# A change to a kernel

A Trainium2 kernel in Tile. Each change is traced through the code before it is run; then its result is given, and at the end why.

## The inputs

From the reference program:

~~~python
D_MODEL = 1024
BATCH = 1
SEQ = 512
DEPTH = 1
GRID_W = 64
CTX_LEN = 256
HEAD_DIM = 64
ATT_W = D_MODEL // 2
NA_HEADS = ATT_W // HEAD_DIM
NA_ROWS_MAX = 8
NA_COLS = 16
NA_QCOLS = 16
SG_W = D_MODEL // 4
SG_GROUPS = 4
SG_CHUNK = 128
CV_W = D_MODEL // 4
CV_GROUPS = 4
CV_KERNEL = 31
MIX_W = ATT_W + SG_W + CV_W
N_IN = 3 * ATT_W + 2 * SG_W + 2 * CV_W
D_FF = 256 * ((8 * D_MODEL // 3 + 255) // 256)
FFN_KERNEL = 3
EPS = 1e-6
NEG_INF = -1e30
ATT_HEADS = 8
ATT_WIDTH = ATT_HEADS * HEAD_DIM
CONV_GROUPS = 8
CONV_WIDTH = D_MODEL - ATT_WIDTH
CONV_K = 3
FFN_CONV_K = 3
D_FF_2 = 2816
Q_BLOCK = 128
RMS_EPS = 1e-6
IN_COLS = 3 * ATT_WIDTH + 3 * CONV_WIDTH + 2 * D_MODEL
IN_SPLITS = (ATT_WIDTH, 2 * ATT_WIDTH, 3 * ATT_WIDTH,
             3 * ATT_WIDTH + CONV_WIDTH, 3 * ATT_WIDTH + 2 * CONV_WIDTH,
             3 * ATT_WIDTH + 3 * CONV_WIDTH, 3 * ATT_WIDTH + 3 * CONV_WIDTH + D_MODEL)
_drawn_inputs = setup_inputs
def setup_inputs(seed=0):
    out = dict(first_inputs(seed))
    for name, value in second_inputs(seed + 1).items():
        if name != "x":
            out[name + "_2"] = value
    return out
def setup_inputs(seed=0):
    import zlib
    import numpy as np
    out = dict(_drawn_inputs(seed))
    spreads = {}
    factors = {'norm1_g': 2.992,
     'na_rpb': 4.91,
     'sg_norm_g': 6.116,
     'sg_norm_b': 8.0,
     'sg_b': 3.152,
     'cv_b': 8.0,
     'cv_norm_g': 18.297,
     'cv_norm_b': 40.027,
     'ffn_conv_b': 21.477,
     'norm2_g': 6.006}
    for name, (base, spread) in spreads.items():
        noise = np.random.default_rng([zlib.crc32(name.encode()), seed]).standard_normal(out[name].shape)
        drawn = base * np.exp(spread * noise) if base else spread * noise
        out[name] = __import__('jax').numpy.asarray(drawn.astype(out[name].dtype))
    for name, factor in factors.items():
        out[name] = (out[name] * factor).astype(out[name].dtype)
    return out
~~~

## The kernel

This version passes the check below. Parts that the changes do not touch are left out, as marked.

~~~python
import math
from contextlib import ExitStack
import numpy as np
import concourse.bass as bass
import concourse.tile as tile
from concourse import mybir
from concourse._compat import with_exitstack
F32 = mybir.dt.float32
F32R = mybir.dt.float32r
AF = mybir.ActivationFunctionType
ALU = mybir.AluOpType
AX = mybir.AxisListType
P = 128
T = 512
D = 1024
KD = D // P
CTX = 256
NEG = -1e30
EPS = 1e-6
FF = 2816
KF = FF // P
ATT_W = 512
KEY0 = (0, 64, 192, 256)
PAT = (0, 1, 1, 2)
def _chan(v):
    v = np.asarray(v)
    return np.ascontiguousarray(v.reshape(-1, P).T)
_PARAMS = {}
def _param_table():
    at, out = 0, {}
    for name, n in (
        ("ada_b", 48), ("norm1_g", 8), ("norm2_g", 8), ("final_norm_g", 8),
        ("cv_b", 2), ("cv_norm_g", 2), ("cv_norm_b", 2), ("cv_w", 62), ("ffn_conv_w", 66),
        ("ffn_conv_b", 22), ("norm_mix_pre_2", 8), ("norm_mix_post_2", 8), ("norm_ffn_pre_2", 8),
        ("norm_ffn_post_2", 8), ("conv_mix_w_2", 12), ("conv_ffn_w_2", 132),
    ):
        out[name] = (at, n)
        at += n
    return out, at
PCOL, NPCOL = _param_table()
def _bias_index():
    qc, qr = np.arange(16)[:, None], np.arange(8)[None, :]
    kc, kr = np.arange(32)[:, None], np.arange(8)[None, :]
    out = np.empty((P, 3, 256), np.int64)
    for pat, (b, a) in enumerate(((0, 0), (1, 8), (3, 32))):
        qcol = (16 * b + qc + 0 * qr).reshape(-1)
        qrow = (0 * qc + qr).reshape(-1)
        kcol = (a + kc + 0 * kr).reshape(-1)
        krow = (0 * kc + kr).reshape(-1)
        start = np.clip(qcol - 8, 0, 48)[:, None]
        inside = (kcol[None] >= start) & (kcol[None] < start + 16)
        r = krow[None] - qrow[:, None] + 7
        c = kcol[None] - qcol[:, None] + 15
        out[:, pat] = np.where(inside, r * 31 + np.clip(c, 0, 30), 15 * 31)
    return out
def layout(inputs):
    g = {k: np.asarray(v) for k, v in inputs.items()}
    f32 = np.float32
    parts = []
    for name, (_, n) in PCOL.items():
        a = g[name]
        if name in ("cv_w", "ffn_conv_w", "conv_mix_w_2", "conv_ffn_w_2"):
            a = a[0]
            parts.append(a.reshape(a.shape[0], -1, P).transpose(2, 1, 0).reshape(P, n))
        else:
            parts.append(_chan(a.reshape(-1)))
    out = {"params": np.concatenate(parts, 1)}
    sgb = g["sg_b"][0]
    out["rows"] = np.concatenate(
        [
            np.broadcast_to(g["sg_norm_g"].reshape(1, 256), (P, 256)),
            np.broadcast_to(g["sg_norm_b"].reshape(1, 256), (P, 256)),
            np.repeat(sgb[0:2], 64, axis=0),
            np.repeat(sgb[2:4], 64, axis=0),
        ],
        1,
    )
    out["sg_wT"] = g["sg_w"][0].transpose(2, 0, 1).reshape(P, 512)
    rpb = np.concatenate([g["na_rpb"][0].reshape(8, -1), np.full((8, 1), NEG, f32)], 1)
    out["rpb"] = rpb[:, _bias_index()]
    out["ada_wT"] = g["ada_w"][0].T
    out["c_rows"] = np.concatenate([g["c"].reshape(1, D), g["c_ctx"].reshape(1, D)], 1)
    out["xT"] = g["x"][0].T
    out["xTc"] = g["x"][0].reshape(8, 64, D).transpose(2, 1, 0).reshape(D, T)
    out["ctxT"] = g["ctx"][0].T
    for name in ("w_in", "w_out", "ffn_w_up", "ffn_w_down", "w_in_2", "w_att_branch_2",
                 "w_conv_branch_2", "w_out_2", "w_up_2", "w_down_2"):
        out[name] = g[name][0]
    return {k: np.ascontiguousarray(v) for k, v in out.items()}
NSLOT = 75
AHEAD = 2
HALF = (slice(0, 256), slice(256, 512))
@with_exitstack
def program(ctx: ExitStack, tc: tile.TileContext, A, outT):
    nc = tc.nc
    V, S, G, PE = nc.vector, nc.scalar, nc.gpsimd, nc.tensor
    def pool(name, bufs, space=None, stack=ctx):
        kw = {"space": space} if space else {"reuse_waits": "tile"}
        return stack.enter_context(tc.tile_pool(name=name, bufs=bufs, **kw))
    ps = pool("ps", 8, bass.MemoryType.PSUM)
    cp = pool("const", 1)
    sm = pool("small", 2)
    wraw_p, whi_p, wlo_p = pool("wraw", 3), pool("whi", 4), pool("wlo", 4)
    sl = pool("slots", NSLOT)
    ctx.enter_context(tc.manual_schedule())
    def bank(name="bank", cols=T):
        return ps.tile([P, cols], F32, tag="b", name=name, padded_shape=[P, T])
    def slot(dt=F32, name="slot", cols=T):
        t = sl.tile([P, T], dt, tag="s", name=name)
        return t if cols == T else t[:, :cols]
    def pair(name, cols=T):
        return slot(F32R, name + "_hi", cols), slot(F32R, name + "_lo", cols)
    def mm3(out, lhs, rhs, start, stop, **kw):
        PE.matmul(out, lhs[0], rhs[0], start=start, stop=False, **kw)
        PE.matmul(out, lhs[0], rhs[1], start=False, stop=False, **kw)
        PE.matmul(out, lhs[1], rhs[0], start=False, stop=stop, **kw)
    def split(hi, lo, src, scale=None, eng=None):
        if scale is None:
            S.activation(hi, src, AF.Copy)
            (eng or V).tensor_sub(lo, src, hi)
        else:
            S.activation(hi, src, AF.Copy, scale=scale)
            V.scalar_tensor_tensor(lo, src, scale, hi, op0=ALU.mult, op1=ALU.subtract)
    class Stream:
        def __init__(self):
            self.pieces, self.units, self.raw, self.got = [], [], [], []
            self.limit = 1 << 30
        def load(self, p):
            while len(self.raw) <= min(p, len(self.pieces) - 1):
                w, k0, nk, c0, ncol = self.pieces[len(self.raw)]
                raw = wraw_p.tile([P, 2048], F32, tag="wraw", name="wraw")[:, : nk * ncol]
                raw = raw.rearrange("p (k n) -> p k n", n=ncol)
                nc.sync.dma_start(raw, w[k0 * P : (k0 + nk) * P, c0 : c0 + ncol].rearrange("(k p) n -> p k n", p=P))
                self.raw.append(raw)
        def need(self, u):
            while len(self.got) <= min(max(u, min(u + AHEAD, self.limit)), len(self.units) - 1):
                p, ks, cs = self.units[len(self.got)]
                self.load(p + 2)
                src = self.raw[p][:, ks, cs]
                nk, n = src.shape[1:]
                hi = whi_p.tile([P, 1024], F32R, tag="whi", name="whi")
                lo = wlo_p.tile([P, 1024], F32R, tag="wlo", name="wlo")
                h, l = (t[:, : nk * n].rearrange("p (k n) -> p k n", n=n) for t in (hi, lo))
                S.activation(h, src, AF.Copy)
                V.tensor_sub(l, src, h)
                self.got.append((h, l))
            return self.got[u]
    ws = Stream()
    class Proj:
        def __init__(self, w, c0, nk, ncol=256, wide=False):
            self.nk, self.at = nk, {}
            first = len(ws.pieces)
            segs = [(k0, min(8, nk - k0)) for k0 in range(0, nk, 8)]
            ws.pieces += [(w, k0, n, c0, ncol) for k0, n in segs]
            if wide:
                for u in range(0, nk, 4):
                    for k in range(4):
                        self.at[0, u + k] = (len(ws.units), k, 0)
                    ws.units.append((first, slice(u, u + 4), slice(0, ncol)))
                return
            per = 2 if nk <= 4 else 1
            for m in range(0, ncol // P, per):
                for s, (k0, n) in enumerate(segs):
                    for k in range(n):
                        for q in range(per):
                            self.at[m + q, k0 + k] = (len(ws.units), k, q * P)
                    ws.units.append((first + s, slice(0, n), slice(m * P, (m + per) * P)))
        def part(self, m, k, n=P):
            u, kk, c = self.at[m, k]
            return [t[:, kk, c : c + n] for t in ws.need(u)]
    def tile_gen(pj, m, acts, b, ts=slice(0, T)):
        for k in range(pj.nk):
            mm3(b[:, ts], pj.part(m, k), [a[:, ts] for a in acts[k]], k == 0, k == pj.nk - 1)
            yield 3
    def tiles(pj, ms, acts, evac):
        for m in ms:
            b = bank()
            yield from tile_gen(pj, m, acts, b)
            evac(m, b)
            tick()
    def run(gen):
        for _ in gen:
            pass
    def take(gen, n):
        for _ in range(n):
            if next(gen, None) is None:
                return
    class Later:
        def __init__(self):
            self.todo, self.rate, self.due = [], 0.0, 0.0
        def add(self, cost, fn, *a):
            self.todo.append((cost, fn, a))
        def tick(self, part=1.0):
            self.due += self.rate * part
            while self.todo and self.due >= self.todo[0][0]:
                cost, fn, a = self.todo.pop(0)
                self.due -= cost
                fn(*a)
            if not self.todo:
                self.due = 0.0
        def rest(self):
            while self.todo:
                _, fn, a = self.todo.pop(0)
                fn(*a)
    lv, lg = Later(), Later()
    def tick(part=1.0):
        lv.tick(part)
        lg.tick(part)
    def rsqrt_col(ssq, n, pre=None):
        def col(name):
            return sm.tile([P, 4], F32, tag=name, name=name)[:, :n]
        v = col("rv")
        if pre is not None:
            V.tensor_mul(v, ssq, pre)
            V.tensor_scalar(v, v, 1.0 / D, EPS, op0=ALU.mult, op1=ALU.add)
        else:
            V.tensor_scalar(v, ssq, 1.0 / D, EPS, op0=ALU.mult, op1=ALU.add)
        s = col("rs")
        S.activation(s, v, AF.Sqrt)
        r = col("rr")
        V.reciprocal(r, s)
        t = col("rt")
        V.tensor_mul(t, r, r)
        V.tensor_mul(t, t, v)
        V.tensor_scalar(t, t, -0.5, 1.5, op0=ALU.mult, op1=ALU.add)
        o = col("ro")
        V.tensor_mul(o, r, t)
        return o
    def sqrt_table():
        S.activation(warm, ones, AF.Sqrt)
    def col_sums(parts, blocks):
        b = bank("sums", cols=len(blocks))
        for i, blk in enumerate(blocks):
            for j, a in enumerate(parts):
                PE.matmul(b[:, i : i + 1], a[:, blk * P : (blk + 1) * P], ones,
                          start=(j == 0), stop=(j == len(parts) - 1))
        return b
    def bcast(col, n):
        b = bank("bc", cols=n * P)
        for i in range(n):
            PE.matmul(b[:, i * P : (i + 1) * P], col[:, i : i + 1].to_broadcast([P, P]), ident,
                      start=True, stop=True)
        return b
    w_in, w2 = A["w_in"], A["w_in_2"]
    p_u = Proj(w_in, 1536, 8)
    p_q = [Proj(w_in, 256 * i, 8) for i in range(2)]
    p_v = [Proj(w_in, 1024 + 256 * i, 8, wide=True) for i in range(2)]
    p_k = [Proj(w_in, 512 + 256 * i, 8) for i in range(2)]
    p_out = [Proj(A["w_out"], 256 * i, 8) for i in range(4)]
    p_up = [[Proj(A["ffn_w_up"], c + 256 * j, 8) for c in (0, FF)] for j in range(KF // 2)]
    p_down = [Proj(A["ffn_w_down"], 256 * i, KF) for i in range(4)]
    p_v2 = [Proj(w2, 1024 + 256 * i, 8, wide=True) for i in range(2)]
    def qk_proj(hp):
        return Proj(w2, hp * P, 8, P), Proj(w2, 512 + hp * P, 8, P)
    p_qk = [None] * 4
    p_cv = [None] * 2
    def cv_proj(j):
        return [Proj(w2, c + 256 * j, 8) for c in (2048, 2560, 1536)]
    p_qk[0] = qk_proj(0)
    p_qk[1] = qk_proj(1)
# ... lines 261 to 263 left out
    p_cv[1] = cv_proj(1)
    p_mg = []
    for j in range(2):
        p_mg.append([
            [Proj(w2, 3072 + j * 512 + q * 256, 8) for q in range(2)],
            Proj(A["w_att_branch_2"], j * 512, 4, 512),
            [Proj(w2, 4096 + j * 512 + q * 256, 8) for q in range(2)],
            Proj(A["w_conv_branch_2"], j * 512, 4, 512),
        ])
    p_out2 = [Proj(A["w_out_2"], 256 * i, 8) for i in range(4)]
    p_up2 = [[Proj(A["w_up_2"], c + 256 * j, 8) for c in (FF, 0)] for j in range(KF // 2)]
    p_down2 = [Proj(A["w_down_2"], 256 * i, KF) for i in range(4)]
    par = cp.tile([P, NPCOL], F32, name="par")
    crow = wraw_p.tile([P, 2048], F32, tag="wraw", name="crow")
    S.dma_start(crow[0:1, :], A["c_rows"])
    S.dma_start(par, A["params"])
    def pc(name, i, n=1):
        a = PCOL[name][0]
        return par[:, a + i : a + i + n]
    xs = []
    for k in range(KD):
        t = slot(name="xs")
        nc.sync.dma_start(t, A["xTc"][k * P : (k + 1) * P, :])
        xs.append(t)
    ones = cp.tile([P, 1], F32, name="ones")
    G.memset(ones, 1.0)
    ident = cp.tile([P, P], F32, name="ident")
    G.memset(ident, 0.0)
    G.affine_select(out=ident, in_=ident, compare_op=ALU.not_equal, fill=1.0, base=0,
                    pattern=[[-1, P]], channel_multiplier=1)
    warm = cp.tile([P, 1], F32, name="warm")
    mod = cp.tile([P, 48], F32, name="mod")
    modc = cp.tile([P, 16], F32, name="modc")
    ones_row = cp.tile([1, P], F32, name="ones_row")
    G.memset(ones_row, 1.0)
    srow = []
    for i in range(4):
        b = bank("c")
        PE.matmul(b, ones_row, crow[0:1, i * T : (i + 1) * T], start=True, stop=True)
        t = slot(name="srow")
        S.activation(t, b, AF.Silu)
        srow.append(t)
    sqrt_table()
    def ada_raw(j):
        out = [slot(name="ada") for _ in range(2)]
        for q in range(2):
            nc.sync.dma_start(out[q], A["ada_wT"][j * P : (j + 1) * P, q * T : (q + 1) * T])
        return out
    def ada_part(raw, j, q, vec, dst):
        init = dst[:, j : j + 1] if q else pc("ada_b", j)
        V.tensor_tensor_reduce(slot(name="adaj"), raw[q], srow[2 * vec + q], 1.0, init,
                               op0=ALU.mult, op1=ALU.add, accum_out=dst[:, j : j + 1])
    xsum = bank("xsum", cols=4)
    for k in range(KD):
        t = slot(name="sq")
        S.activation(t, xs[k], AF.Square)
        for i in range(4):
            PE.matmul(xsum[:, i : i + 1], t[:, i * P : (i + 1) * P], ones, start=(k == 0 and i == 0),
                      stop=(k == KD - 1), skip_group_check=True)
    rxb = bcast(rsqrt_col(xsum, 4), 4)
    rxs = slot(name="rxs")
    S.activation(rxs, rxb, AF.Copy)
    gs = cp.tile([P, 8], F32, name="gs")
    h = [None] * KD
    raws = {}
    W0, NF = 1792, 6
    first = [bank(f"first{m}") for m in range(NF)]
    fw = {}
    def first_w(p):
        wr = wraw_p.tile([P, 2048], F32, tag="wraw", name="wraw")[:, : 2 * NF * P].rearrange("p (k n) -> p k n", k=2)
        nc.sync.dma_start(wr, w_in[p * 256 : (p + 1) * 256, W0 : W0 + NF * P].rearrange("(k p) n -> p k n", p=P))
        for kk in range(2):
            hi = whi_p.tile([P, 1024], F32R, tag="whi", name="whi")[:, : NF * P]
            lo = wlo_p.tile([P, 1024], F32R, tag="wlo", name="wlo")[:, : NF * P]
            fw[2 * p + kk] = hi, lo, wr[:, kk, :]
    def first_mod(k):
        for j in (KD + k, k):
            for q in range(2):
                ada_part(raws[j], j, q, 0, mod)
        V.scalar_tensor_tensor(gs[:, k : k + 1], mod[:, KD + k : KD + k + 1], 1.0, pc("norm1_g", k), op0=ALU.add, op1=ALU.mult)
    def first_h(k):
        h[k] = pair("h")
        g_, s_ = gs[:, k : k + 1], mod[:, k : k + 1]
        S.activation(h[k][0], xs[k], AF.Identity, scale=g_, bias=s_)
        S.activation(xs[k], xs[k], AF.Identity, scale=g_, bias=s_)
    def first_mm(k):
        V.tensor_sub(h[k][1], xs[k], h[k][0])
        hi, lo, _ = fw.pop(k)
        for m in range(NF):
            mm3(first[m], (hi[:, m * P : (m + 1) * P], lo[:, m * P : (m + 1) * P]), h[k], k == 0, k == KD - 1)
    for k in range(KD):
        for j in (KD + k, k):
            raws[j] = ada_raw(j)
        if k % 2 == 0:
            first_w(k // 2)
        hi, lo, wr = fw[k]
        S.activation(hi, wr, AF.Copy)
        G.tensor_sub(lo, wr, hi)
        if k < 2:
            V.tensor_mul(xs[k], xs[k], rxb)
        else:
            G.tensor_mul(xs[k], xs[k], rxs)
        first_mod(k)
        if k:
            first_mm(k - 1)
        first_h(k)
    first_mm(KD - 1)
    cs = []
    for q in range(4):
        t = slot(name="cs")
        nc.sync.dma_start(t.rearrange("p (k n) -> p k n", k=2), A["ctxT"][q * 256 : (q + 1) * 256, :].rearrange("(k p) n -> p k n", p=P))
        cs += [t[:, :CTX], t[:, CTX:]]
    rows = slot(name="rows"), slot(name="rows", cols=256)
    sgw = slot(name="sgw")
    gmean = cp.tile([P, 2], F32, name="gmean")
    G.memset(gmean, 0.0)
    G.memset(gmean[0:64, 0:1], 1.0 / 64)
    G.memset(gmean[64:128, 1:2], 1.0 / 64)
    center = cp.tile([P, P], F32, name="center")
    G.memset(center, 0.0)
    G.memset(center[0:64, 0:64], -1.0 / 64)
    G.memset(center[64:128, 64:128], -1.0 / 64)
    G.tensor_add(center, center, ident)
    cneg_r = cp.tile([P, P], F32R, name="cneg_r")
    ident_r = cp.tile([P, P], F32R, name="ident_r")
    cneg = slot(name="cneg", cols=P)
    G.memset(cneg, 0.0)
    G.affine_select(out=cneg, in_=cneg, compare_op=ALU.is_gt, fill=NEG, base=0,
                    pattern=[[-1, P]], channel_multiplier=1)
    G.tensor_scalar(ident_r, ident, 1.0, 0.0, op0=ALU.mult, op1=ALU.add)
    G.tensor_scalar(cneg_r, cneg, 1.0, 0.0, op0=ALU.mult, op1=ALU.add)
    def by_row(ap):
        return ap.rearrange("p (c r) -> p r c", r=8)
    def rows_of(ap):
        return ap.rearrange("p (r c) -> p r c", r=8)
    sig, vg, u = [None] * 2, [None] * 2, [None] * 2
    ag = [None] * 2
    cacc = slot(name="cacc", cols=CTX)
    S.activation(cacc, cs[0], AF.Square)
    for k in range(1, KD):
        csq = slot(name="sq", cols=CTX)
        S.activation(csq, cs[k], AF.Square)
        if k < KD - 1:
            G.tensor_add(cacc, cacc, csq)
    for j in range(2 * KD):
        for q in range(2):
            lv.add(0.62, ada_part, raws[j], j, q, 1, modc)
    lv.rate = 4.5
    def first_out():
        for m in range(2):
            sig[m] = slot(name="sig")
            S.activation(rows_of(sig[m]), by_row(first[4 + m]), AF.Sigmoid)
            ag[m] = slot(name="ag")
            V.tensor_mul(rows_of(ag[m]), by_row(first[2 + m]), rows_of(sig[m]))
        for m in range(2):
            vg[m] = slot(name="vg")
            S.activation(rows_of(vg[m]), by_row(first[m]), AF.Gelu_apprx_tanh)
    def evac_u(m, b):
        u[m] = slot(name="u")
        S.activation(rows_of(u[m]), by_row(b), AF.Gelu_apprx_tanh)
    qp, kp, kcp = [None] * 4, [None] * 4, [None] * 4
    def evac_q(i, b):
        qp[i] = pair("q")
        split(*qp[i], b, scale=0.125)
    first_out()
    run(tiles(p_u, (0, 1), h, evac_u))
    rcs = col_sums((cacc, csq), (0, 1))
    rc_ = rsqrt_col(rcs, 2)
    nc.sync.dma_start(rows[0], A["rows"][:, :512])
    nc.sync.dma_start(rows[1], A["rows"][:, 512:])
    nc.sync.dma_start(sgw, A["sg_wT"])
    run(tiles(p_q[0], (0,), h, lambda m, b: evac_q(m, b)))
    rcb = bcast(rc_, 2)
    rcbs = slot(name="rcbs", cols=CTX)
    S.activation(rcbs, rcb, AF.Copy)
    for k in range(KD):
        G.tensor_mul(cs[k], cs[k], rcbs)
    sgp = pair("sg")
    split(*sgp, sgw, eng=G)
    mv = sm.tile([P, 8], F32, tag="mv", name="mv", bufs=1)
    vt_ = []
    for i in range(4):
        b = bank("vgT", cols=256)
        for m in range(2):
            PE.transpose(b[:, m * P : (m + 1) * P], vg[m][:, i * P : (i + 1) * P], ident)
        g_ = slot(name="vgt", cols=256)
        S.activation(g_, b, AF.Copy)
        vt_.append(g_)
    run(tiles(p_q[0], (1,), h, lambda m, b: evac_q(m, b)))
    for i in range(4):
        st = sm.tile([P, 6], F32, tag="st", name="st")
        V.bn_stats(st, vt_[i])
        V.bn_aggr(mv[:, 2 * i : 2 * i + 2], st)
    sd = sm.tile([P, 4], F32, tag="sd", name="sd")
    V.tensor_scalar_add(sd, mv.rearrange("p (i s) -> p s i", s=2)[:, 1, :], EPS)
    S.activation(sd, sd, AF.Sqrt)
    V.reciprocal(sd, sd)
    vn = []
    for i in range(4):
        V.tensor_scalar(vt_[i], vt_[i], mv[:, 2 * i : 2 * i + 1], sd[:, i : i + 1], op0=ALU.subtract, op1=ALU.mult)
        G.tensor_mul(vt_[i], vt_[i], rows[0][:, 0:256])
        G.tensor_add(vt_[i], vt_[i], rows[0][:, 256:512])
        t = slot(F32R, "vn")
        vn.append((t[:, :256], t[:, 256:]))
    run(tiles(p_q[1], (0,), h, lambda m, b: evac_q(2 + m, b)))
    for i in range(4):
        split(*vn[i], vt_[i])
    lv.rest()
    raws.clear()
    gsc = cp.tile([P, 8], F32, name="gsc")
    V.scalar_tensor_tensor(gsc, modc[:, 8:16], 1.0, pc("norm1_g", 0, 8), op0=ALU.add, op1=ALU.mult)
    hc = []
    for k in range(KD):
        t = slot(F32R, "hc")
        hc.append((t[:, :CTX], t[:, CTX:]))
        g_, s_ = gsc[:, k : k + 1], modc[:, k : k + 1]
        S.activation(hc[k][0], cs[k], AF.Identity, scale=g_, bias=s_)
        G.tensor_scalar(cs[k], cs[k], g_, s_, op0=ALU.mult, op1=ALU.add)
        V.tensor_sub(hc[k][1], cs[k], hc[k][0])
    run(tiles(p_q[1], (1,), h, lambda m, b: evac_q(2 + m, b)))
    sgo = [slot(name="sgo") for _ in range(2)]
    def gating(pr):
        for n2 in range(2):
            b = bank("mix")
            for n in range(2):
                lhs = [vn[2 * n2 + n][q][:, pr * P : (pr + 1) * P] for q in range(2)]
                mm3(b[:, n * 256 : (n + 1) * 256], lhs, [q[:, pr * 256 : (pr + 1) * 256] for q in sgp], True, True)
            for gg in range(2):
                r = slice(64 * gg, 64 * gg + 64)
                bv = b.rearrange("p (n g q) -> p g n q", n=2, g=2)[r, gg]
                ov = sgo[pr].rearrange("p (n q) -> p n q", q=P)[r, 2 * n2 : 2 * n2 + 2]
                bb = rows[1][r, pr * P : (pr + 1) * P].unsqueeze(1).to_broadcast([64, 2, P])
                V.tensor_add(ov, bv, bb)
        G.tensor_mul(sgo[pr], sgo[pr], u[pr])
    NV = 21
    conv = []
    def tap(m, i):
        o = slice(max(0, 15 - i), min(T, T + 15 - i))
        return o, ag[m][:, o.start + i - 15 : o.stop + i - 15], pc("cv_w", m * 31 + i)
    def tap_v(m, i, acc, start):
        o, src, w = tap(m, i)
        if start:
            V.tensor_scalar(acc, src, w, pc("cv_b", m), op0=ALU.mult, op1=ALU.add)
        else:
            V.scalar_tensor_tensor(acc[:, o], src, w, acc[:, o], op0=ALU.mult, op1=ALU.add)
    def tap_g(m, i, acc):
        o, src, w = tap(m, i)
        t = slot(name="tapt")
        G.tensor_scalar(t[:, o], src, w, 0.0, op0=ALU.mult, op1=ALU.add)
        G.tensor_add(acc[:, o], acc[:, o], t[:, o])
    for m in range(2):
        acc, accg = slot(name="cacc"), slot(name="cacg")
        order = [15] + [i for i in range(31) if i != 15]
        for n, i in enumerate(order[:NV]):
            lv.add(0.66, tap_v, m, i, acc, n == 0)
        lg.add(0.2, lambda a: G.memset(a, 0.0), accg)
        for i in order[NV:]:
            lg.add(1.8, tap_g, m, i, accg)
        conv.append((acc, accg))
    ada_q, ada_live = [], {}
    def ada_load():
        if ada_q:
            j = ada_q.pop(0)
            ada_live[j] = ada_raw(j)
    def ada_later(j, q):
        ada_part(ada_live[j], j, q, 0, mod)
        if q:
            del ada_live[j]
            ada_load()
    def ada_queue(js):
        ada_q.extend(js)
        for _ in range(3):
            ada_load()
        for j in js:
            for q in range(2):
                lv.add(0.62, ada_later, j, q)
    ada_queue(range(16, 24))
    lv.rate, lg.rate = 3.0, 2.6
    pa = ExitStack()
    bp = pool("bias", 2, stack=pa)
    biases = {}
    def load_bias(hd):
        t = bp.tile([P, 4, 256], F32, tag="bias", name="bias")
        nc.sync.dma_start(t[:, 0:3, :], A["rpb"][hd])
        G.memset(t[:, 3, :], 0.0)
        biases[hd] = t
    vt = [pair(f"v{i}") for i in range(4)]
    vc = [pair(f"vc{i}") for i in range(2)]
    vs = [pair(f"vs{i}") for i in range(3)]
    def v_tile(pj, half, src, i, dst):
        cols = slice(256 * half, 256 * half + 256)
        b = bank("v", cols=256)
        for k in range(KD):
            mm3(b, [src[k][q][:, i * P : (i + 1) * P] for q in range(2)], pj.part(0, k, 256), k == 0, k == KD - 1)
        split(dst[0][:, cols], dst[1][:, cols], b)
        tick(0.5)
    for half in range(2):
        for i in range(4):
            v_tile(p_v[half], half, h, i, vt[i])
        if half == 0:
            gating(0)
        else:
            gating(1)
            for i in range(3):
                for q in range(2):
                    G.tensor_scalar(vs[i][q][0:64, :], vt[i][q][64:128, :], 1.0, 0.0, op0=ALU.mult, op1=ALU.add)
                    G.tensor_scalar(vs[i][q][64:128, :], vt[i + 1][q][0:64, :], 1.0, 0.0, op0=ALU.mult, op1=ALU.add)
        for i in range(2):
            v_tile(p_v[half], half, hc, i, vc[i])
    del vn, sgp, vg
    load_bias(0)
    for half in range(2):
        for m in range(2):
            i = 2 * half + m
            b, bc_ = bank("k"), bank("kc", cols=CTX)
            for k in range(KD):
                w_ = p_k[half].part(m, k)
                mm3(b, w_, h[k], k == 0, k == KD - 1)
                mm3(bc_, w_, hc[k], k == 0, k == KD - 1)
            kp[i] = pair("k")
            split(*kp[i], b)
            t = slot(F32R, "kc")
            kcp[i] = (t[:, :CTX], t[:, CTX:])
            split(*kcp[i], bc_)
            tick(1.5)
    del h, hc
    cat = [pair(f"cat{i}") for i in range(4)] + [None] * 4
    NA = 32
    st_e, st_t, st_p, st_o = {}, {}, {}, {}
    def att_scores(n):
        hd, blk = divmod(n, 4)
        hp, j = divmod(hd, 2)
        r = slice(64 * j, 64 * j + 64)
        qs = slice(blk * P, (blk + 1) * P)
        ks = slice(KEY0[blk], KEY0[blk] + 256)
        s = bank("s")
        q2 = [t[r, qs] for t in qp[hp]]
        mm3(s[:, :256], q2, [t[r, ks] for t in kp[hp]], True, True)
        mm3(s[:, 256:], q2, [t[r, :] for t in kcp[hp]], True, True)
        return s
    def att_exp(n, s):
        hd, blk = divmod(n, 4)
        e = slot(name="e")
        nm = sm.tile([P, 1], F32, tag="nm", name="nm", bufs=4)
        pat = PAT[blk]
        V.tensor_tensor_reduce(e.rearrange("p (a b) -> p a b", a=2), s.rearrange("p (a b) -> p a b", a=2),
                               biases[hd][:, pat :: 3 - pat, :], -1.0, 3e38, op0=ALU.add, op1=ALU.min, accum_out=nm)
        den = sm.tile([P, 1], F32, tag="den", name="den", bufs=4)
        S.activation(e, e, AF.Exp, bias=nm, scale=-1.0, accum_out=den)
        st_e[n] = [e, den]
    def att_diag(n):
        rd = sm.tile([P, 1], F32, tag="rd", name="rd", bufs=4)
        V.reciprocal(rd, st_e[n][1])
        dg = sm.tile([P, P], F32, tag="dg", name="dg", bufs=3)
        G.tensor_scalar(dg, ident, rd, 0.0, op0=ALU.mult, op1=ALU.add)
        st_e[n][1] = dg
    def att_turn(n):
        e, dg = st_e.pop(n)
        pt = bank("pt")
        for c in range(4):
            PE.matmul(pt[:, c * P : (c + 1) * P], e[:, c * P : (c + 1) * P], dg, start=True, stop=True)
        st_t[n] = pt
    def att_hi(n):
        st_p[n] = pair("pt")
        S.activation(st_p[n][0], st_t[n], AF.Copy)
    def att_lo(n):
        V.tensor_sub(st_p[n][1], st_t.pop(n), st_p[n][0])
    def att_out(n):
        hd, blk = divmod(n, 4)
        vsl = slice(hd * 64, hd * 64 + 64)
        if blk == 0:
            st_o[hd] = bank("o")
        p_ = st_p.pop(n)
        for c, v_ in enumerate((vt[:2], vs[:2], vs[1:], vt[2:])[blk] + vc):
            mm3(st_o[hd][0:64, blk * P : (blk + 1) * P], [t[:, vsl] for t in v_],
                [t[:, c * P : (c + 1) * P] for t in p_], blk == 0 and c == 0, blk == 3 and c == 3, skip_group_check=True)
    def att_done(n):
        hd, blk = divmod(n, 4)
        if blk == 3:
            hp, j = divmod(hd, 2)
            r = slice(64 * j, 64 * j + 64)
            split(*[rows_of(t[r, :]) for t in cat[hp]], by_row(st_o.pop(hd)[0:64, :]))
    lv.rate, lg.rate = 0.5, 1.3
    for n in range(NA + 6):
        if n < NA:
            if n % 4 == 0 and n < NA - 4:
                load_bias(n // 4 + 1)
            s = att_scores(n)
# ... lines 652 to 666 left out
    pa.close()
    lv.rest()
    lg.rest()
    rsv = sm.tile([P, 16], F32, tag="rsv", name="rsv", bufs=1)
    cen = []
    for m in range(2):
        acc, accg = conv[m]
        V.tensor_add(acc, acc, accg)
        b = bank("center")
        PE.matmul(b, center, acc, start=True, stop=True)
        t = slot(name="cen")
        S.activation(t, b, AF.Copy)
        s2 = slot(name="sq")
        S.activation(s2, b, AF.Square)
        vb = bank("var", cols=8)
        for i in range(4):
            PE.matmul(vb[:, 2 * i : 2 * i + 2], s2[:, i * P : (i + 1) * P], gmean, start=True, stop=True)
        V.tensor_scalar_add(rsv[:, 8 * m : 8 * m + 8], vb, EPS)
        cen.append(t)
    S.activation(rsv, rsv, AF.Sqrt)
    V.reciprocal(rsv, rsv)
# ... lines 688 to 690 left out
    for m in range(2):
        b = bank("rsb")
        wide = slot(name="wide")
        V.tensor_copy(wide.rearrange("p (g c) -> p g c", c=64), rsv[:, 8 * m : 8 * m + 8].unsqueeze(2).to_broadcast([P, 8, 64]))
        for i in range(4):
            PE.matmul(b[:, i * P : (i + 1) * P], wide[:, i * P : (i + 1) * P], ident, start=True, stop=True)
        V.tensor_mul(cen[m], cen[m], b)
        S.activation(cen[m], cen[m], AF.Silu, scale=pc("cv_norm_g", m), bias=pc("cv_norm_b", m))
        cat[6 + m] = pair(f"cat{6 + m}")
        split(*cat[6 + m], cen[m])
    def ended_by_norm(pjs, late, acts, evac, square, chain, follow=None, between=None):
# ... lines 702 to 704 left out
        def early(m, b, i0):
            i = i0 + m
            evac(i, b, slice(0, T))
            t = acc if i == 0 else slot(name="sq")
            square(i, t, b, slice(0, T))
            if i:
                G.tensor_add(acc, acc, t)
        for i in range(whole):
            run(tiles(pjs[i // 2], (i % 2,), acts, lambda m, b: early(i % 2, b, i - i % 2)))
        if between:
            between()
        sqrt_table()
        ends = {i: (bank(), slot(name="sq")) for i in range(whole, 8)}
        def half(ts):
            for i in range(whole, 8):
                b, t = ends[i]
                yield from tile_gen(pjs[i // 2], i % 2, acts, b, ts)
                evac(i, b, ts)
                square(i, t, b, ts)
        def sums(hf):
            return rsqrt_col(col_sums([acc] + [ends[i][1] for i in range(whole, 8)], (2 * hf, 2 * hf + 1)), 2)
        n = late * nk
        run(half(HALF[0]))
        g = half(HALF[1])
        take(g, max(6, n * 3 // 8))
        r = sums(0)
        take(g, max(6, n // 4))
        bc = bcast(r, 2)
        ch = chain(0, HALF[0], bc)
        take(ch, 2)
        run(g)
        run(ch)
        if follow is None:
            run(chain(1, HALF[1], bcast(sums(1), 2)))
            return
        a, b = follow(HALF[0])
# ... lines 741 to 748 left out
        ws.limit = 1 << 30
# ... lines 750 to 752 left out
        def pair_gen(q, ts):
            gens = [tile_gen(pjs[0][q], m, acts, bs[2 * q + m], ts) for m in range(2)]
            for _ in zip(*gens):
                yield 6
        def follow(ts):
            return pair_gen(0, ts), pair_gen(1, ts)
        ws.limit = pjs[0][1].at[1, 0][0]
# ... lines 760 to 771 left out
    gs2 = cp.tile([P, 8], F32, name="gs2")
    h2 = [None] * 8
    def evac_y(i, b, ts):
        V.scalar_tensor_tensor(x1[i][:, ts], b[:, ts], mod[:, 16 + i : 17 + i], x1[i][:, ts], op0=ALU.mult, op1=ALU.add)
    def square_y(i, t, b, ts):
        S.activation(t[:, ts], x1[i][:, ts], AF.Square)
    def chain_y(hf, ts, rb):
        for k in range(8):
            if hf == 0:
                h2[k] = pair("h2")
            t = slot(name="xr", cols=256)
            V.scalar_tensor_tensor(t, x1[k][:, ts], gs2[:, k : k + 1], rb, op0=ALU.mult, op1=ALU.mult)
            s_ = mod[:, 24 + k : 25 + k]
            S.activation(h2[k][0][:, ts], t, AF.Identity, bias=s_)
            V.scalar_tensor_tensor(h2[k][1][:, ts], t, s_, h2[k][0][:, ts], op0=ALU.add, op1=ALU.subtract)
            yield k + 1
    act = [None] * KF
    gate = {}
    def evac_g(i, b):
        t = slot(name="cv")
        w = [pc("ffn_conv_w", 3 * i + n) for n in range(3)]
        S.activation(t, b, AF.Identity, scale=w[1], bias=pc("ffn_conv_b", i))
        V.scalar_tensor_tensor(t[:, 1:], b[:, : T - 1], w[0], t[:, 1:], op0=ALU.mult, op1=ALU.add)
        V.scalar_tensor_tensor(t[:, : T - 1], b[:, 1:], w[2], t[:, : T - 1], op0=ALU.mult, op1=ALU.add)
        gate[i] = t
    def evac_up(i, b):
        t = gate.pop(i)
        S.activation(t, t, AF.Silu)
        V.tensor_mul(t, t, b)
        act[i] = pair("act")
        split(*act[i], t, eng=G)
    def between():
        lv.rest()
        V.scalar_tensor_tensor(gs2, mod[:, 32:40], 1.0, pc("norm2_g", 0, 8), op0=ALU.add, op1=ALU.mult)
        ada_queue(range(40, 48))
        lv.rate = 0.6
    ada_queue(range(24, 40))
    lv.rate = 3.6
    ffn_up(p_up, (p_out, 2, cat, evac_y, square_y, chain_y), h2, evac_g, evac_up, between)
    lv.rest()
    gg = cp.tile([P, 8], F32, name="gg")
# ... lines 813 to 833 left out
    rab = cp.tile([P, 4], F32, name="rab")
    R8 = cp.tile([P, 8], F32, name="R8")
    R = slot(name="R")
    def values(half, bs):
        for k in range(KD):
            w_ = p_v2[half].part(0, k, 256)
            for i in range(4):
                mm3(bs[i], [hb[k][q][:, i * P : (i + 1) * P] for q in range(2)], w_, k == 0, k == KD - 1)
                yield 3
    def values_out(half, bs):
        cols = slice(256 * half, 256 * half + 256)
        for i in range(4):
            split(v2[i][0][:, cols], v2[i][1][:, cols], bs[i], scale=rab[:, i : i + 1])
# ... lines 847 to 852 left out
    ra2 = sm.tile([P, 4], F32, tag="ra2", name="ra2")
# ... lines 854 to 867 left out
    def evac_q2(hp, b):
        qs2[hp] = pair("q2")
        split(*qs2[hp], b)
    def evac_k2(hp, b):
        t = slot(name="kf")
        V.tensor_mul(t, b, R)
        ks2[hp] = pair("k2")
        split(*ks2[hp], t, eng=G)
    def qk_gen(hp):
        pq, pk = p_qk[hp]
        yield from tiles(pq, (0,), hb, lambda m, b: evac_q2(hp, b))
        yield from tiles(pk, (0,), hb, lambda m, b: evac_k2(hp, b))
    ycf = [None] * 4
    uu = {}
    def evac_cc(i, b):
        uu[i] = slot(name="cc")
        V.tensor_mul(uu[i], b, R)
    def evac_cx(i, b):
        t = slot(name="cx")
        V.tensor_mul(t, b, R)
        G.tensor_mul(uu[i], uu[i], t)
    def evac_cb(i, b):
        w = [pc("conv_mix_w_2", 3 * i + n) for n in range(3)]
        t = slot(name="cy")
        a = uu.pop(i)
        S.activation(t, a, AF.Copy, scale=w[2])
        V.scalar_tensor_tensor(t[:, 1:], a[:, : T - 1], w[1], t[:, 1:], op0=ALU.mult, op1=ALU.add)
        V.scalar_tensor_tensor(t[:, 2:], a[:, : T - 2], w[0], t[:, 2:], op0=ALU.mult, op1=ALU.add)
        V.tensor_mul(t, t, b)
        G.tensor_mul(t, t, R)
        ycf[i] = t
    def conv_gen(j):
        for pj, f in zip(p_cv[j], (evac_cc, evac_cx, evac_cb)):
            yield from tiles(pj, (0, 1), hb, lambda m, b: f(2 * j + m, b))
    def beside():
        for g in (qk_gen(1), conv_gen(0), qk_gen(2), qk_gen(3), conv_gen(1)):
            yield from g
# ... lines 905 to 917 left out
        PE.matmul(z, q_[0], k_[0], start=True, stop=False)
        PE.matmul(z[:, nk - P :], ident_r, cneg_r, start=False, stop=False, skip_group_check=True)
        PE.matmul(z, q_[0], k_[1], start=False, stop=False)
        PE.matmul(z, q_[1], k_[0], start=False, stop=True)
        keep, beta = slot(name="keep", cols=nk), slot(name="beta", cols=nk)
        S.activation(keep, z, AF.Sigmoid, scale=R8[:, 4 + b : 5 + b])
        S.activation(beta, z, AF.Sigmoid, scale=R8[:, b : b + 1])
        sw[n] = keep, beta
    def st_weights(n):
        keep, beta = sw[n]
        nk = beta.shape[1]
        V.tensor_tensor_scan(keep[:, ::-1], keep[:, ::-1], keep[:, ::-1], 1.0, ALU.mult, ALU.bypass)
        V.tensor_mul(beta[:, : nk - 1], beta[:, : nk - 1], keep[:, 1:])
        sw[n] = beta
    def st_turn(n):
        b = 3 - n % 4
        w_ = sw.pop(n)
        pt = bank("wT", cols=(b + 1) * P)
        for c in range(b + 1):
            PE.transpose(pt[:, c * P : (c + 1) * P], w_[:, c * P : (c + 1) * P], ident)
        swp[n] = pt
    def st_parts(n):
        hd, b = divmod(n, 4)
        b = 3 - b
        if b == 3:
            t = [pair("wt") for _ in range(2)]
            t2 = slot(F32R, "wt")
            swt[hd] = [t[0], [x[:, :384] for x in t[1]], (t2[:, :256], t2[:, 256:]), [x[:, 384:] for x in t[1]]]
        pt = swp.pop(n)
        for c in range(b + 1):
            cs_ = slice((b - c) * P, (b - c + 1) * P)
            split(*[t[:, cs_] for t in swt[hd][c]], pt[:, c * P : (c + 1) * P])
    def st_out(n):
        hd, b = divmod(n, 4)
        if b != 3:
            return
        vsl = slice(hd * 64, hd * 64 + 64)
        o = bank("o2")
        for i in range(4):
            mm3(o[0:64, i * P :], [t[:, vsl] for t in v2[i]], swt[hd][i], i == 0, i == 3)
        del swt[hd]
        so[n] = o
    def st_done(n):
        hd, b = divmod(n, 4)
        if b == 3:
            hp, j = divmod(hd, 2)
            r = slice(64 * j, 64 * j + 64)
            split(*[t[r, :] for t in o2[hp]], so.pop(n)[0:64, :])
# ... lines 966 to 989 left out
    def evac_gate(d, i, b):
        d[i] = slot(name="gate")
        V.tensor_mul(d[i], b, R)
        S.activation(d[i], d[i], AF.Sigmoid)
    def evac_ya(i, b):
        V.tensor_mul(ga[i], ga[i], b)
    def evac_yc(i, b):
        g_ = gc.pop(i)
        V.tensor_mul(g_, g_, b)
        a_ = ga.pop(i)
        V.tensor_add(a_, a_, g_)
        mg[i] = pair("mg")
        split(*mg[i], a_)
# ... lines 1003 to 1010 left out
    of = [None] * 8
# ... lines 1012 to 1014 left out
    def evac_o(i, b, ts):
        if of[i] is None:
            of[i] = slot(name="of")
        S.activation(of[i][:, ts], b[:, ts], AF.Copy, scale=pc("norm_mix_post_2", i))
    def square_o(i, t, b, ts):
        S.activation(t[:, ts], b[:, ts], AF.Square)
# ... lines 1021 to 1038 left out
    def chain_o2(k, ts):
        g_ = pc("norm_ffn_pre_2", k)
        S.activation(h2[k][0][:, ts], x1[k][:, ts], AF.Copy, scale=g_)
        V.scalar_tensor_tensor(h2[k][1][:, ts], x1[k][:, ts], g_, h2[k][0][:, ts], op0=ALU.mult, op1=ALU.subtract)
    R3 = slot(name="R3")
    gl = {}
    def conv3(i, b):
        y = slot(name="y")
        V.tensor_mul(y, b, R3)
        t = slot(name="cv")
        w = [pc("conv_ffn_w_2", 3 * i + n) for n in range(3)]
        S.activation(t, y, AF.Copy, scale=w[2])
        V.scalar_tensor_tensor(t[:, 1:], y[:, : T - 1], w[1], t[:, 1:], op0=ALU.mult, op1=ALU.add)
        V.scalar_tensor_tensor(t[:, 2:], y[:, : T - 2], w[0], t[:, 2:], op0=ALU.mult, op1=ALU.add)
        return t
    def evac_g2(i, b):
        if i == 0:
            r3 = rsqrt_col(col_sums((acc3, last3), range(4)), 4)
            S.activation(R3, bcast(r3, 4), AF.Copy)
        gl[i] = conv3(KF + i, b)
    def evac_a2(i, b):
        S.activation(gl[i], gl[i], AF.Gelu_apprx_tanh)
        t = conv3(i, b)
        V.tensor_mul(t, t, gl.pop(i))
        act[i] = pair("act")
        split(*act[i], t, eng=G)
    ffn_up(p_up2, (p_out2, 2, mg, evac_o, square_o, chain_o), h2, evac_g2, evac_a2)
    fo = [None] * 8
    def evac_f(i, b, ts):
        if fo[i] is None:
            fo[i] = slot(name="fo")
        S.activation(fo[i][:, ts], b[:, ts], AF.Copy, scale=pc("norm_ffn_post_2", i))
    def chain_f(hf, ts, rb):
        for k in range(8):
            o_ = fo[k][:, ts]
            V.tensor_mul(o_, o_, rb)
            (G if k % 2 else V).tensor_add(o_, o_, x1[k][:, ts])
            nc.sync.dma_start(outT[k * P : (k + 1) * P, ts], o_)
            yield k + 1
    ended_by_norm(p_down2, 1, act, evac_f, square_o, chain_f)
def kernel(**inputs):
# ... lines 1080 to 1083 left out
    aps = {
        n: nc.dram_tensor(f"in_{n}", a.shape, mybir.dt.from_np(a.dtype), kind="ExternalInput").ap()
        for n, a in arrays.items()
    }
    outT = nc.dram_tensor("out_T", (D, T), F32, kind="ExternalOutput").ap()
# ... lines 1089 to 1093 left out
~~~

## The check

Each version is built for the chip and then run in the instruction-level simulator with its race detector on. The run must end, and the outputs must be finite and agree with the reference within bounds. A version can fail by a data race, a semaphore race, a deadlock, NaN or inf, wrong values, a read of memory that it has not written, or a refusal by the build. The simulator fills memory that was never written with NaN and refuses most reads of bytes that still belong to an earlier tile. Tile gives a tile its slot at its first write; tiles of one tag take their slots in the order in which the code first writes them, while other ready work may be reordered; a deadlock over slots is found when the kernel is built.

## Change 1, to the kernel above

~~~diff
--- before.py
+++ after.py
@@ -79,7 +79,7 @@
     rpb = np.concatenate([g["na_rpb"][0].reshape(8, -1), np.full((8, 1), NEG, f32)], 1)
     out["rpb"] = rpb[:, _bias_index()]
     out["ada_wT"] = g["ada_w"][0].T
-    out["c_rows"] = np.concatenate([g["c"].reshape(1, D), g["c_ctx"].reshape(1, D)], 1)
+    out["c_rows"] = np.concatenate([g["c"].reshape(1, D), g["c_ctx"].reshape(1, D)], 1).reshape(4, T)
     out["xT"] = g["x"][0].T
     out["xTc"] = g["x"][0].reshape(8, 64, D).transpose(2, 1, 0).reshape(D, T)
     out["ctxT"] = g["ctx"][0].T
@@ -199,7 +199,9 @@
             if not self.todo:
                 self.due = 0.0
         def rest(self):
-            while self.todo:
+            self.until(0)
+        def until(self, left):
+            while len(self.todo) > left:
                 _, fn, a = self.todo.pop(0)
                 fn(*a)
     lv, lg = Later(), Later()
@@ -273,18 +275,19 @@
     p_out2 = [Proj(A["w_out_2"], 256 * i, 8) for i in range(4)]
     p_up2 = [[Proj(A["w_up_2"], c + 256 * j, 8) for c in (FF, 0)] for j in range(KF // 2)]
     p_down2 = [Proj(A["w_down_2"], 256 * i, KF) for i in range(4)]
-    par = cp.tile([P, NPCOL], F32, name="par")
-    crow = wraw_p.tile([P, 2048], F32, tag="wraw", name="crow")
-    S.dma_start(crow[0:1, :], A["c_rows"])
-    S.dma_start(par, A["params"])
-    def pc(name, i, n=1):
-        a = PCOL[name][0]
-        return par[:, a + i : a + i + n]
     xs = []
     for k in range(KD):
         t = slot(name="xs")
         nc.sync.dma_start(t, A["xTc"][k * P : (k + 1) * P, :])
         xs.append(t)
+        if k == 0:
+            crow = slot(name="crow")
+            S.dma_start(crow[0:4, :], A["c_rows"])
+            par = cp.tile([P, NPCOL], F32, name="par")
+            S.dma_start(par, A["params"])
+    def pc(name, i, n=1):
+        a = PCOL[name][0]
+        return par[:, a + i : a + i + n]
     ones = cp.tile([P, 1], F32, name="ones")
     G.memset(ones, 1.0)
     ident = cp.tile([P, P], F32, name="ident")
@@ -294,16 +297,12 @@
     warm = cp.tile([P, 1], F32, name="warm")
     mod = cp.tile([P, 48], F32, name="mod")
     modc = cp.tile([P, 16], F32, name="modc")
-    ones_row = cp.tile([1, P], F32, name="ones_row")
-    G.memset(ones_row, 1.0)
-    srow = []
-    for i in range(4):
+    def silu_row(i):
         b = bank("c")
-        PE.matmul(b, ones_row, crow[0:1, i * T : (i + 1) * T], start=True, stop=True)
+        PE.matmul(b, ident[0:4, i : i + 1].to_broadcast([4, P]), crow[0:4, :], start=True, stop=True)
         t = slot(name="srow")
         S.activation(t, b, AF.Silu)
-        srow.append(t)
-    sqrt_table()
+        return t
     def ada_raw(j):
         out = [slot(name="ada") for _ in range(2)]
         for q in range(2):
@@ -313,16 +312,21 @@
         init = dst[:, j : j + 1] if q else pc("ada_b", j)
         V.tensor_tensor_reduce(slot(name="adaj"), raw[q], srow[2 * vec + q], 1.0, init,
                                op0=ALU.mult, op1=ALU.add, accum_out=dst[:, j : j + 1])
-    xsum = bank("xsum", cols=4)
+    srow, xsq = [], []
     for k in range(KD):
         t = slot(name="sq")
-        S.activation(t, xs[k], AF.Square)
-        for i in range(4):
-            PE.matmul(xsum[:, i : i + 1], t[:, i * P : (i + 1) * P], ones, start=(k == 0 and i == 0),
-                      stop=(k == KD - 1), skip_group_check=True)
-    rxb = bcast(rsqrt_col(xsum, 4), 4)
-    rxs = slot(name="rxs")
-    S.activation(rxs, rxb, AF.Copy)
+        if k in (4, 6):
+            V.tensor_mul(t, xs[k], xs[k])
+        else:
+            S.activation(t, xs[k], AF.Square)
+        if 0 < k < KD - 1:
+            V.tensor_add(xsq[0], xsq[0], t)
+        else:
+            xsq.append(t)
+        if k in (1, 3):
+            srow.append(silu_row(k // 2))
+        if k == 3:
+            sqrt_table()
     gs = cp.tile([P, 8], F32, name="gs")
     h = [None] * KD
     raws = {}
@@ -333,14 +337,19 @@
         wr = wraw_p.tile([P, 2048], F32, tag="wraw", name="wraw")[:, : 2 * NF * P].rearrange("p (k n) -> p k n", k=2)
         nc.sync.dma_start(wr, w_in[p * 256 : (p + 1) * 256, W0 : W0 + NF * P].rearrange("(k p) n -> p k n", p=P))
         for kk in range(2):
-            hi = whi_p.tile([P, 1024], F32R, tag="whi", name="whi")[:, : NF * P]
-            lo = wlo_p.tile([P, 1024], F32R, tag="wlo", name="wlo")[:, : NF * P]
-            fw[2 * p + kk] = hi, lo, wr[:, kk, :]
+            fw[2 * p + kk] = wr[:, kk, :]
     def first_mod(k):
         for j in (KD + k, k):
             for q in range(2):
                 ada_part(raws[j], j, q, 0, mod)
         V.scalar_tensor_tensor(gs[:, k : k + 1], mod[:, KD + k : KD + k + 1], 1.0, pc("norm1_g", k), op0=ALU.add, op1=ALU.mult)
+    def first_split(k):
+        wr = fw[k]
+        hi = whi_p.tile([P, 1024], F32R, tag="whi", name="whi")[:, : NF * P]
+        lo = wlo_p.tile([P, 1024], F32R, tag="wlo", name="wlo")[:, : NF * P]
+        S.activation(hi, wr, AF.Copy)
+        G.tensor_sub(lo, wr, hi)
+        fw[k] = hi, lo
     def first_h(k):
         h[k] = pair("h")
         g_, s_ = gs[:, k : k + 1], mod[:, k : k + 1]
@@ -348,25 +357,37 @@
         S.activation(xs[k], xs[k], AF.Identity, scale=g_, bias=s_)
     def first_mm(k):
         V.tensor_sub(h[k][1], xs[k], h[k][0])
-        hi, lo, _ = fw.pop(k)
+        hi, lo = fw.pop(k)
         for m in range(NF):
             mm3(first[m], (hi[:, m * P : (m + 1) * P], lo[:, m * P : (m + 1) * P]), h[k], k == 0, k == KD - 1)
     for k in range(KD):
         for j in (KD + k, k):
             raws[j] = ada_raw(j)
-        if k % 2 == 0:
+        if k in (0, 2, 4):
             first_w(k // 2)
-        hi, lo, wr = fw[k]
-        S.activation(hi, wr, AF.Copy)
-        G.tensor_sub(lo, wr, hi)
+    first_mod(0)
+    first_split(0)
+    rxb = bcast(rsqrt_col(col_sums(xsq, range(4)), 4), 4)
+    rxs = slot(name="rxs")
+    S.activation(rxs, rxb, AF.Copy)
+    for k in range(KD):
         if k < 2:
             V.tensor_mul(xs[k], xs[k], rxb)
-        else:
-            G.tensor_mul(xs[k], xs[k], rxs)
-        first_mod(k)
+    for k in range(KD):
+        if k < KD - 2:
+            G.tensor_mul(xs[k + 2], xs[k + 2], rxs)
+        if k < KD - 1:
+            first_split(k + 1)
+            if k == 0:
+                first_w(3)
+            elif k == 2:
+                ws.load(0)
         if k:
+            first_mod(k)
             first_mm(k - 1)
         first_h(k)
+        if k in (4, 5):
+            srow.append(silu_row(k - 2))
     first_mm(KD - 1)
     cs = []
     for q in range(4):
@@ -398,13 +419,6 @@
         return ap.rearrange("p (r c) -> p r c", r=8)
     sig, vg, u = [None] * 2, [None] * 2, [None] * 2
     ag = [None] * 2
-    cacc = slot(name="cacc", cols=CTX)
-    S.activation(cacc, cs[0], AF.Square)
-    for k in range(1, KD):
-        csq = slot(name="sq", cols=CTX)
-        S.activation(csq, cs[k], AF.Square)
-        if k < KD - 1:
-            G.tensor_add(cacc, cacc, csq)
     for j in range(2 * KD):
         for q in range(2):
             lv.add(0.62, ada_part, raws[j], j, q, 1, modc)
@@ -426,7 +440,15 @@
         qp[i] = pair("q")
         split(*qp[i], b, scale=0.125)
     first_out()
-    run(tiles(p_u, (0, 1), h, evac_u))
+    run(tiles(p_u, (0,), h, evac_u))
+    cacc = slot(name="cacc", cols=CTX)
+    S.activation(cacc, cs[0], AF.Square)
+    for k in range(1, KD):
+        csq = slot(name="sq", cols=CTX)
+        S.activation(csq, cs[k], AF.Square)
+        if k < KD - 1:
+            G.tensor_add(cacc, cacc, csq)
+    run(tiles(p_u, (1,), h, evac_u))
     rcs = col_sums((cacc, csq), (0, 1))
     rc_ = rsqrt_col(rcs, 2)
     nc.sync.dma_start(rows[0], A["rows"][:, :512])
@@ -468,19 +490,20 @@
     run(tiles(p_q[1], (0,), h, lambda m, b: evac_q(2 + m, b)))
     for i in range(4):
         split(*vn[i], vt_[i])
-    lv.rest()
-    raws.clear()
-    gsc = cp.tile([P, 8], F32, name="gsc")
-    V.scalar_tensor_tensor(gsc, modc[:, 8:16], 1.0, pc("norm1_g", 0, 8), op0=ALU.add, op1=ALU.mult)
+    run(tiles(p_q[1], (1,), h, lambda m, b: evac_q(2 + m, b)))
     hc = []
-    for k in range(KD):
-        t = slot(F32R, "hc")
-        hc.append((t[:, :CTX], t[:, CTX:]))
-        g_, s_ = gsc[:, k : k + 1], modc[:, k : k + 1]
-        S.activation(hc[k][0], cs[k], AF.Identity, scale=g_, bias=s_)
-        G.tensor_scalar(cs[k], cs[k], g_, s_, op0=ALU.mult, op1=ALU.add)
-        V.tensor_sub(hc[k][1], cs[k], hc[k][0])
-    run(tiles(p_q[1], (1,), h, lambda m, b: evac_q(2 + m, b)))
+    def make_hc():
+        lv.until(n_later)
+        raws.clear()
+        gsc = cp.tile([P, 8], F32, name="gsc")
+        V.scalar_tensor_tensor(gsc, modc[:, 8:16], 1.0, pc("norm1_g", 0, 8), op0=ALU.add, op1=ALU.mult)
+        for k in range(KD):
+            t = slot(F32R, "hc")
+            hc.append((t[:, :CTX], t[:, CTX:]))
+            g_, s_ = gsc[:, k : k + 1], modc[:, k : k + 1]
+            S.activation(hc[k][0], cs[k], AF.Identity, scale=g_, bias=s_)
+            G.tensor_scalar(cs[k], cs[k], g_, s_, op0=ALU.mult, op1=ALU.add)
+            V.tensor_sub(hc[k][1], cs[k], hc[k][0])
     sgo = [slot(name="sgo") for _ in range(2)]
     def gating(pr):
         for n2 in range(2):
@@ -511,6 +534,7 @@
         t = slot(name="tapt")
         G.tensor_scalar(t[:, o], src, w, 0.0, op0=ALU.mult, op1=ALU.add)
         G.tensor_add(acc[:, o], acc[:, o], t[:, o])
+    n_mods = len(lv.todo)
     for m in range(2):
         acc, accg = slot(name="cacc"), slot(name="cacg")
         order = [15] + [i for i in range(31) if i != 15]
@@ -538,6 +562,7 @@
             for q in range(2):
                 lv.add(0.62, ada_later, j, q)
     ada_queue(range(16, 24))
+    n_later = len(lv.todo) - n_mods
     lv.rate, lg.rate = 3.0, 2.6
     pa = ExitStack()
     bp = pool("bias", 2, stack=pa)
@@ -559,6 +584,8 @@
         tick(0.5)
     for half in range(2):
         for i in range(4):
+            if half == 0 and i == 1:
+                make_hc()
             v_tile(p_v[half], half, h, i, vt[i])
         if half == 0:
             gating(0)
~~~

### Trace

1. The hunks in diff order.
 - `c_rows` becomes shape (4, 512).
 - `Later.rest` becomes `until(0)`.
 - `crow` moves from tag `wraw` to a slot, rows 0:4. `par` and `crow` are loaded inside the `xs` loop, and `pc` is defined after it.
 - `ones_row` goes. `silu_row(i)` selects a row of `crow` with a column of `ident`.
 - Squares are summed into `xsq[0]` on two engines, with `xsq[1]` the last one. `srow` grows at k=1 and k=3, and `xsum` goes.
 - `first_w` only loads. `first_split` allocates whi/wlo.
 - The first loop is re-pipelined. It issues `first_w(3)` and `ws.load(0)` inside, and `silu_row(2)` and `silu_row(3)` at k=4 and k=5.
 - The `cacc` squares move between the two `p_u` tiles.
 - `make_hc` moves into the v loop, with `n_mods` and `n_later` as counts.

2. `silu_row` values. The old row i was `crow[0:1, i*T:(i+1)*T]`. After `.reshape(4, T)` the same 512 numbers lie in partition i. The matmul `ident[0:4, i:i+1].to_broadcast([4, P])` by `crow[0:4, :]` gives out[m,n] = sum over p<4 of ident[p,i]·crow[p,n] = crow[i,n] on all 128 rows. K=4, M=128, N=512 fp32 is one 2 KiB bank, and both operands start at partition 0. The zero-step stationary operand has the form that `bcast` already gives `PE.matmul`. Only rows 0:4 of `crow` are read, and the DMA writes exactly those. `ident` is filled by `G.affine_select` ahead of the call. The values agree.

3. Which `srow` exists when? `if k in (1, 3): srow.append(silu_row(k // 2))` appends rows 0 and 1. `first_mod(0)` comes after that loop and reads `srow[2 * vec + q]` with vec 0, so indices 0 and 1. Rows 2 and 3 are appended by `silu_row(k - 2)` at k=4 and k=5. Their readers are the vec=1 entries of `lv`, whose first tick is in `tiles(p_u, (0,), ...)`, later. The index is never out of range.

4. Sum of squares. k=0 appends t0, k=1..6 add into `xsq[0]`, k=7 appends t7, so `0 < k < KD - 1` covers each square once. For k=4 and k=6 `V.tensor_mul(t, xs[k], xs[k])` writes the whole slot. `col_sums(xsq, range(4))` opens column i with start at j=0 and closes it at j=1 before column i+1 starts. The Trainium skill (PSUM) says that a `first_mm` clears bits over the bank but not data. Could column 1's start destroy column 0? Its group is finished by then and its data stays. The result is the same four per-token sums.

5. The first loop's data order.
 - Before it: `first_mod(0)`, `first_split(0)`, and xs[0], xs[1] scaled on V with `rxb`.
 - Trip k=0: G scales xs[2]. `first_split(1)` reads fw[1], loaded by `first_w(0)`. Then `first_w(3)` fills fw[6] and fw[7], and `first_h(0)` runs.
 - Trip k=3: G scales xs[5], `first_split(4)` follows, then `first_mod(3)`, `first_mm(2)`, `first_h(3)`. xs[3] was scaled at k=1.
 - Trip k=5: xs[7] is scaled and `first_split(6)` reads fw[6], loaded at k=0.
 - Trip k=7: no scaling and no split; `first_mod(7)`, `first_mm(6)`, `first_h(7)`, and then `first_mm(7)` outside.

 Every h[k] uses normalized xs and a finished gs column. `fw.pop(k)` finds the pair (hi, lo), since split k ran at trip k-1.

6. The wraw ring, three buffers. Tiles 0, 1 and 2 come from `first_w(0..2)`. Tile 3 (`first_w(3)`) needs tile 0's readers, which are splits 0 and 1. Split 1 is issued just above it in trip 0. Tile 4 (`ws.load(0)`, trip 2) needs tile 1's readers, splits 2 and 3. Split 3 precedes it in the same trip. Do the later pieces 1 and 2 close a cycle? They replace tiles 2 and 3, read by splits 4 to 7, all issued before `p_u`. `load` loops `while len(self.raw) <= min(p, ...)`, so piece 0 is not loaded twice. All waits point backwards.

7. whi/wlo, four buffers. At trip k the pairs of k-1, k and k+1 are alive, three in all. Pair 4 takes pair 0's buffer; `first_mm(0)` ran at trip 1 and split 4 is at trip 3. No forward wait exists.

8. PSUM, eight banks. Before `first_mm(0)` the users are two "c" banks, "sums" and "bc". The last readers of "bc" are the `rxs` copy and the two V multiplies, all before trip 0. From trip 1 the six `first` banks are open, and trips 4 and 5 add one "c" bank read by the Silu. At most eight are needed even if both "c" banks are alive. Does the start in "c" clear a partial sum? It sits in its own bank, and the zero region is confined to that bank.

9. Slots, 75, counted to the last reader. At trip 0: xs 8, crow 1, srow 2, xsq 2, raws 32, rxs 1, h 2, some adaj: about 50. At trip 5: xs 4, crow 1, srow 4, raws 32, rxs 1, h 12, adaj: about 56. At the moved `cacc` one tick has passed, so 4.5/0.62 = 7 `ada_part` entries are issued and 25 raws remain. With h 16, srow 4, cs 4, vg 2, ag 2, u 1, cacc and a few squares this is under 65. Does `raws.clear()` coming later hold slots? If Python references held them, h 16 + raws 32 + xs 8 + cs 4 + srow 4 + sig, ag, vg, u 8 + rows and sgw 3 would already be 75 in the passing kernel before any q pair. The last reader is therefore what counts.

10. `make_hc`. It needs all 32 vec=1 entries. Six ticks at 4.5 cover 27 against 19.84, so they are already issued and `n_mods` is 0. `n_later` = 2·21 + 16 = 58. After the first `v_tile`, tick(0.5) adds 1.5 and pops two taps, so 56 remain and `until(58)` issues nothing. Were mods left over, they would stand first in the FIFO, so the count would still force them. `modc` is complete before `gsc`.

11. Readers of `hc`. `make_hc()` runs at half 0, i=1. The first reader is `v_tile(p_v[half], half, hc, i, vc[i])` after that inner loop, with eight entries appended. cs was scaled by `G.tensor_mul(cs[k], cs[k], rcbs)` earlier, and the squares of raw cs are issued before that. Live slots there, at most: h 16, cs 4, q 8, u 2, ag 2, vn 4, sgp 2, rows 2, srow 2, conv 4, ada 6, v 2, hc 8, total 62 plus short temporaries. Afterwards the set is that of the old order. `n_later` and `hc` are closure names bound before the call, and `del h, hc` on a cell variable is legal.

12. Removed code. `ones_row` and `xsum` have no other printed user. The left-out lines in chain_o, ended_by_norm, evac_d, ffn_up, kernel and st_scores are not shown, and nothing rests on them. Sqrt and Silu now alternate on the scalar engine; the skill (ScalarE) says the compiler places a table load before each activation that needs one, so this costs time only.

13. Weighing. No fault was met. The riskiest access is `first_w(3)` and `ws.load(0)` reusing wraw buffers inside the loop. It is closed by `first_split(k + 1)` standing ahead of both. Second is the deferred `make_hc`, closed by `lv.until(n_later)` on a FIFO. The forecast is a pass.

Verdict before the run: it passes the check (chance of passing: 90 in 100).

### Result

The version passed the check.

## Why change 1 passed

A near version deadlocked:

~~~text
DeadlockException: Deadlock detected!
Tile wraw_220 (needed by I-221, InstDMACopy from kernel.py::338) is waiting for a slot of tag 'wraw' (without tag= or offset=, a tile's tag is its name) of pool 'wraw' (bufs=3); all of that tag's slots are held by wraw_154, wraw_176, wraw_198.
If the tiles on a line above must be live at the same time, raise bufs= for their tag or give some of them another tag.
  line 1112, in kernel: with tile.TileContext(nc) as tc:
~~~

From that version to this one:

~~~diff
--- before.py
+++ after.py
@@ -338,7 +338,5 @@
         nc.sync.dma_start(wr, w_in[p * 256 : (p + 1) * 256, W0 : W0 + NF * P].rearrange("(k p) n -> p k n", p=P))
         for kk in range(2):
-            hi = whi_p.tile([P, 1024], F32R, tag="whi", name="whi")[:, : NF * P]
-            lo = wlo_p.tile([P, 1024], F32R, tag="wlo", name="wlo")[:, : NF * P]
-            fw[2 * p + kk] = hi, lo, wr[:, kk, :]
+            fw[2 * p + kk] = wr[:, kk, :]
     def first_mod(k):
         for j in (KD + k, k):
@@ -347,7 +345,10 @@
         V.scalar_tensor_tensor(gs[:, k : k + 1], mod[:, KD + k : KD + k + 1], 1.0, pc("norm1_g", k), op0=ALU.add, op1=ALU.mult)
     def first_split(k):
-        hi, lo, wr = fw[k]
+        wr = fw[k]
+        hi = whi_p.tile([P, 1024], F32R, tag="whi", name="whi")[:, : NF * P]
+        lo = wlo_p.tile([P, 1024], F32R, tag="wlo", name="wlo")[:, : NF * P]
         S.activation(hi, wr, AF.Copy)
         G.tensor_sub(lo, wr, hi)
+        fw[k] = hi, lo
     def first_h(k):
         h[k] = pair("h")
@@ -357,5 +358,5 @@
     def first_mm(k):
         V.tensor_sub(h[k][1], xs[k], h[k][0])
-        hi, lo, _ = fw.pop(k)
+        hi, lo = fw.pop(k)
         for m in range(NF):
             mm3(first[m], (hi[:, m * P : (m + 1) * P], lo[:, m * P : (m + 1) * P]), h[k], k == 0, k == KD - 1)
@@ -363,7 +364,6 @@
         for j in (KD + k, k):
             raws[j] = ada_raw(j)
-        if k % 2 == 0:
+        if k in (0, 2, 4):
             first_w(k // 2)
-    ws.load(0)
     first_mod(0)
     first_split(0)
@@ -379,4 +379,8 @@
         if k < KD - 1:
             first_split(k + 1)
+            if k == 0:
+                first_w(3)
+            elif k == 2:
+                ws.load(0)
         if k:
             first_mod(k)
~~~

The riskiest spot is the `wraw` ring of three buffers. The two loops take five tiles from it: four from `first_w` and one from `ws.load(0)`. Here only `if k in (0, 2, 4):` runs ahead, filling the three buffers. `first_w(3)` stands in trip 0 after `first_split(1)`, so both readers of tile 0, splits 0 and 1, are already issued. `ws.load(0)` stands in trip 2 after `first_split(3)`, so tile 1's readers, splits 2 and 3, are too.

The near version called `first_w(k // 2)` at k = 0, 2, 4 and 6, then `ws.load(0)`, all before `first_split(0)`. Its message fits: wraw_220 is the fourth tile, waiting while wraw_154, wraw_176 and wraw_198 hold all three buffers. Their readers, the splits, were written only after that DMA. That a buffer frees only after its last reader, and that split 1, the last reader of wraw_154, could not run while that DMA waited, is inferred from the message. Moving the `whi`/`wlo` tile() calls into `first_split` should not matter, since a slot is given at first write (not run alone).

The old kernel split the two pieces of each load in the load's own trip and the next one, so the fourth `first_w` followed the splits of earlier tiles. In the near version the build found the deadlock, so nothing was run.

On a chip. No chip run of this version is shown, and a pass in the simulator leaves that open.

The trace in hindsight. The forecast was right. Step 6 decided it: it paired each reuse of a `wraw` buffer with the split standing ahead of it, and those are the lines the near version lacked. Step 1 is false where it says squares are "summed into `xsq[0]` on two engines": the adds are all `V.tensor_add(xsq[0], xsq[0], t)`, and only the squaring is shared between S and V. The sums hold: 7 entries issued and 25 raws left, 48 named slots at trip 0, 62 in step 11, 58 and then 56 queue entries in step 10. Two of the lists are too long, on the safe side: in step 9 the two `xsq` tiles had their last reader, `col_sums`, before trip 0, and in step 11 only the two `conv` tiles of m=0 have been written when `make_hc` runs. The pass settles the slot, bank and `make_hc` order doubts for the build and simulator. No step rested on left-out lines.

To carry over. When loads are hoisted ahead of the loop that consumes them, count the tiles taken from the ring before the first reader is written; past `bufs`, each further load waits for the last reader of the buffer it takes, so nothing that this reader needs may stand behind the load.
